# A change to a kernel

A Trainium2 kernel in raw Bass. Each change is traced through the code before it is run; then its result is given, and at the end why.

## The inputs

From the reference program:

~~~python
D_MODEL = 1024
BATCH = 1
SEQ = 512
DEPTH = 2
N_MEM = 256
RMS_EPS = 1e-6
N_SUBNORMS = 6
ML_HEADS = 4
ML_QK_DIM = D_MODEL // 2 // ML_HEADS
ML_V_DIM = D_MODEL // ML_HEADS
ML_CHUNK = 64
ML_GATE_CAP = 15.0
ML_IN_WIDTH = 2 * ML_HEADS * ML_QK_DIM + 2 * D_MODEL + 2 * ML_HEADS
SB_HEADS = 16
SB_HEAD_DIM = D_MODEL // SB_HEADS
SB_BLOCK = 128
XA_HEADS = 4
XA_HEAD_DIM = D_MODEL // XA_HEADS
D_FF = -(-8 * D_MODEL // (3 * 256)) * 256
N_ML_LAYERS = (DEPTH + 1) // 2
N_SB_LAYERS = DEPTH // 2
DEPTH_2 = 1
N_META = 16
HGRN_HEAD_V = 128
HGRN_WIDTH = D_MODEL // 2
HGRN_HEADS = HGRN_WIDTH // HGRN_HEAD_V
HGRN_EXPAND = 128
HGRN_KDIM = HGRN_HEADS * HGRN_EXPAND
CHUNK = 64
POOL_WINDOWS = (2, 4, 8, 16)
POOL_GROUPS = len(POOL_WINDOWS)
POOL_WIDTH = D_MODEL // 2
POOL_GROUP_DIM = POOL_WIDTH // POOL_GROUPS
D_FF_2 = 2816
CONV_WIDTH = 3
EPS = 1e-6
LOG_FLOOR = 1e-30
SPLITS = (HGRN_KDIM, HGRN_KDIM, HGRN_WIDTH, HGRN_WIDTH, POOL_WIDTH, D_MODEL, D_MODEL)
def setup_inputs(seed=0):
    out = dict(first_inputs(seed))
    for name, value in second_inputs(seed + 1).items():
        if name != "x":
            out[name + "_2"] = value
    return out
def setup_inputs(seed=0):
    import zlib
    import numpy as np
    out = dict(_drawn_inputs(seed))
    spreads = {}
    factors = {'ml_head_gain': 2.762,
     'meta_tokens_2': 2.862,
     'mix_norm_post_2': 3.044,
     'hgrn_out_norm_2': 5.481,
     'pool_scale_2': 4.024,
     'ffn_norm_post_2': 3.34,
     'ffn_conv_b_2': 8.0}
    for name, (base, spread) in spreads.items():
        noise = np.random.default_rng([zlib.crc32(name.encode()), seed]).standard_normal(out[name].shape)
        drawn = base * np.exp(spread * noise) if base else spread * noise
        out[name] = __import__('jax').numpy.asarray(drawn.astype(out[name].dtype))
    for name, factor in factors.items():
        out[name] = (out[name] * factor).astype(out[name].dtype)
    return out
~~~

## The kernel

This version passes the check below. Parts that the changes do not touch are left out, as marked.

~~~python
from contextlib import ExitStack
import numpy as np
import concourse.bass as bass
from concourse import mybir
from concourse.alu_op_type import AluOpType as ALU
F32 = mybir.dt.float32
F32R = mybir.dt.float32r
I32 = mybir.dt.int32
ACT = mybir.ActivationFunctionType
AX = mybir.AxisListType
P = 128
D = 1024
DT = D // P
S = 512
META = 16
N = S + META
# ... lines 17 to 24 left out
XA_H, XA_D = 4, 256
# ... lines 26 to 34 left out
VEC = {}
# ... lines 36 to 51 left out
class Signal:
    def __init__(self, sem):
        self.sem, self.n = sem, 0
    def up(self, by=1):
        self.n += by
        return self.sem, by
    def now(self):
        return self.sem, self.n
    def at(self, n):
        return self.sem, n
# ... lines 62 to 64 left out
        self.at = -(-nc.sbuf_base // 64) * 64
    def place(self, name, shape, dt=F32, over=None):
        size = 4 * int(np.prod(shape[1:]))
        at = self.at if over is None else over
# ... lines 69 to 81 left out
def shape_constants():
# ... lines 83 to 93 left out
    for n, b in enumerate(LEVELS):
# ... lines 95 to 118 left out
CUT = META + S // 2
LAST = {1: 2, 2: 1, 4: 2, 5: 1, 6: 2, 7: 1}
HALVES = [(META, CUT), (CUT, N)]
Y_HALVES = {p: [(G0 if p == 6 else META, CUT), (CUT, N)] for p in LAST}
X_HALVES = {p + 1: [({5: 0, 6: G0}.get(p, META), CUT), (CUT, N)] for p in LAST}
def counts(by_halves, whole, halved):
    at, before = 0, []
# ... lines 126 to 130 left out
ADDS = counts(Y_HALVES, 8, lambda p: 16)
Y_SUMS = counts(Y_HALVES, 8, lambda p: 8 + LAST[p])
Y_RSTDS = counts(Y_HALVES, 1, lambda p: 2)
step = lambda n, k, h=0: STEPS[n] + 8 * h + k + 1
summed = lambda n, k: 7 * n + k
added = lambda p, k, h=0: ADDS[p] + 8 * h + k + 1
POST = ["g01", "g03", "g05", "g11", "g13", "g15", "mix_post", "ffn_post"]
def build(nc, units, xT, memT, vecs_d, gates_w, gates_b, pool_w, conv_d, consts_d, masks_d, out):
    assert units.shape[0] == UNITS
    ctx = ExitStack()
    with ctx:
        pe, act, dve, pool, sp = nc.tensor, nc.scalar, nc.vector, nc.gpsimd, nc.sync
        m = Map(nc)
        sb = m.place
        sem = lambda name: Signal(ctx.enter_context(nc.semaphore(name)))
# ... lines 146 to 149 left out
        y_ffn = sb("y_ffn", [P, DT, N], F32, over=y_wide)[:, :, META:]
# ... lines 151 to 156 left out
        rstd_y = sb("rstd_y", [P, N])
# ... lines 158 to 175 left out
        ps = ctx.enter_context(nc.psum_tensor("ps", [P, 8, 512], F32))
# ... lines 177 to 180 left out
            if len(shape) == 2:
                return v.rearrange("p (a b) -> p a b", b=shape[1])
            if len(shape) == 3:
                return v.rearrange("p (a b c) -> p a b c", b=shape[1], c=shape[2])
            return v
        def halves(name, at, *shape):
            assert at + int(np.prod(shape)) <= ARENA
            v = sb(name, [P, *shape], F32R, over=arena_at + 4 * at)
# ... lines 189 to 195 stand in the diff
        SQ_SPLIT = {6: 4, 7: 6}
        X_MEAN = {6: 4}
        STEPS_BEHIND_KEY = ((), (0,), (1,), (), (2,), (3,), (), (4,))
        HI_BEFORE_SQUARE = {2: (0, 3), 3: (0, 3), 5: (0, 3), 6: (3,), 7: (1, 3)}
        UNSCALED_BEFORE_SQUARE = {1: ((0, 0), (0, 1)), 4: ((1, 0),), 5: ((1, 1),)}
        tmp = area(tmp_at, 4, N)
        const = lambda name: consts[:, slice(*CONST[name])]
        ident, ones = const("ident"), const("ones")
        col = lambda name, k: vecs[:, VEC[name] * DT + k:VEC[name] * DT + k + 1]
# ... lines 205 to 224 left out
        den = [acc[:, 0:S], rstd_y[:, 0:S]]
# ... lines 226 to 279 left out
        gate_ahead = lambda o: (area(_a, N), area(_a + N, N), acc, rstd_y)[o]
        assert _a + 2 * N <= late
        y_mix2 = area(2 * DT * N, DT, N)
        landed = [sem(f"unit_landed{j}") for j in range(LAND)]
        unit_hi, unit_lo, unit_done = sem("unit_hi"), sem("unit_lo"), sem("unit_multiplied")
        x_loaded = [sem(f"x_loaded{n}") for n in range(DT // 2)]
        vecs_loaded, consts_loaded, gates_loaded, mem_loaded, mix_loaded, stored = (
            sem(n) for n in ("vecs_loaded", "consts_loaded", "gates_loaded", "mem_loaded", "mix_loaded", "out_stored"))
        full = [sem(f"bank{b}_full") for b in range(8)]
        emptied = [sem(f"bank{b}_emptied") for b in range(8)]
        act_own, dve_own, pool_own = sem("act_own"), sem("dve_own"), sem("pool_own")
# ... lines 291 to 297 stand in the diff
        ml_og_at, ml_arg, ml_exp, ml_sq, ml_r, ml_scaled, ml_w_sum, ml_h_sq = (
            sem(n) for n in ("ml_og", "ml_args", "ml_decays", "ml_num_squared", "ml_h_rstd", "ml_h_scaled", "ml_w_summed", "ml_h_squares_added"))
        xa_max, xa_p, xa_pT_at = (sem(n) for n in ("xa_max", "xa_weights", "xa_wT_hi"))
        xa_q_hi_at, xa_q_lo_at, xa_kv_hi_at, xa_kv_lo_at = (sem(n) for n in ("xa_q_hi", "xa_q_lo", "xa_kv_hi", "xa_kv_lo"))
        hid_at, silu_at, hid_hi_at, hid_lo_at, conv_at = (sem(n) for n in ("hid", "gate_act", "hid_hi", "hid_lo", "gate_conv"))
        sb_split, sb_stacked, sb_c, sb_prefix, sb_sp, sb_lo_at, sb_a0, sb_a = (
            sem(n) for n in ("sb_split", "sb_stacked", "sb_consts", "sb_prefix", "sb_softplus", "sb_lo", "sb_weights0", "sb_weights"))
        mix_gam, mix_exp, mix_sig, mix_clip, mix_log, mix_pool, mix_g, mix_scaled, mix_gated = (
            sem(n) for n in ("mix_bound", "mix_exp", "mix_sigmoid", "mix_clipped", "mix_logs", "mix_pooled", "mix_g", "mix_scaled", "mix_gated"))
        hg_qk, hg_i, hg_arg, hg_eA, hg_eB, hg_k, hg_q, hg_sc, hg_it, hg_kt, hg_st, hg_ke, hg_o, hg_osq, hg_r, hg_end = (
            sem(n) for n in ("hg_qk", "hg_i", "hg_args", "hg_exp_k", "hg_exp_q", "hg_keys", "hg_queries", "hg_scores", "hg_i_tok",
                             "hg_k_tok", "hg_state", "hg_ends", "hg_o", "hg_o_squared", "hg_rstd", "hg_normed"))
        sg_at, z_at, b_hi_at, b_lo_at, gate_scaled = (sem(n) for n in ("sg", "z", "branch_hi", "branch_lo", "gate_scaled"))
        holder = {}
        ready_at, emptied_at, emptied_by, banks_at = {}, {}, {}, {}
        def holds(name, banks, ready):
            s = emptied[banks[0]]
            s.n += 1
            ready_at[name], emptied_at[name], emptied_by[name], banks_at[name] = ready, (s.sem, s.n), (s.sem, 1), banks
# ... lines 317 to 341 left out
        def tensor_engine():
            begun = [-1]
            def await_empty(banks):
                for b in banks:
                    if b in holder:
                        pe.wait_ge(*holder[b])
# ... lines 348 to 351 left out
            def tile(u, q, k, rhs, parts, banks, first, last, at=0):
# ... lines 353 to 355 left out
                for h, (w, which) in enumerate(((hi, 0), (hi, 1), (lo, 0))):
# ... lines 357 to 360 left out
            def output(name, o, outs, rhs, parts, banks, arrive=None, before={}):
                await_empty(banks)
                tiles = outs[o]
                for n, (uj, q, k) in enumerate(tiles):
# ... lines 365 to 375 left out
            def mean(name, sum_, parts, bank):
                for b, (c0, c1) in enumerate(parts):
                    await_empty([bank + b])
                    pe.matmul(ps[:, bank + b, 0:c1 - c0], ones, sum_[:, c0:c1], start=True, stop=True).then_inc(*full[bank + b].up())
                    holds((name, b), [bank + b], full[bank + b].now())
            def last_outputs(p, name, outs, rhs, banks_of, other_bank):
                first = DT - LAST[p]
                for h, (c0, c1) in enumerate(Y_HALVES[p]):
                    for o in range(first, DT):
                        bank = other_bank[o] if h else banks_of(o)[0]
                        await_empty([bank])
                        tiles = outs[o]
                        for n, (uj, q, k) in enumerate(tiles):
# ... lines 389 to 395 left out
                        holds((name, o, h), [bank], unit_done.at(UNIT[name] + tiles[-1][0] + 1) if h else full[bank].now())
            def half_mean(p, h):
                pe.wait_ge(*y_sum.at(Y_SUMS[p] + 8 + (LAST[p] if h else 0)))
                mean(("y", p, h), acc, [Y_HALVES[p][h]], 5)
            def last_mean():
                c0, c1 = Y_HALVES[7][1]
                pe.wait_ge(*y_sum.at(Y_SUMS[7] + 8))
                await_empty([5])
                pe.matmul(ps[:, 5, 0:c1 - c0], ones, acc[:, c0:c1], start=True, stop=False)
# ... lines 405 to 410 stand in the diff
                    if len(parts(o)) == 2:
                        return parts(o)[h], banks_of(o)[h], 0
                    c0, c1 = parts(o)[0]
                    return ((CUT, c1) if h else (c0, CUT)), banks_of(o)[0], (CUT - c0 if h else 0)
                def half_tile(o, h, k):
                    part, bank, at = place(o, h)
                    if k == 0 and (h == 0 or at == 0):
                        await_empty([bank])
# ... lines 419 to 439 left out
            def head(n, name, banks_of, abreast, part_of=None):
                parts = part_of or (lambda o: PRE[n][1])
                for o in range(abreast):
                    await_empty(banks_of(o))
# ... lines 444 to 453 left out
            def by_token(name, u_, n_blocks, between=(), bank=None, passes=None):
                between, bank = dict(between), bank or (lambda g, b: n_blocks * g + b)
                passes = passes or [(g, range(n_blocks)) for g in range(2)]
                for at, (g, blocks) in enumerate(passes):
                    units_end = all(g != g_ for g_, _ in passes[at + 1:])
                    for j in range(4):
                        u = UNIT[name] + 4 * g + j
                        for kk in range(2):
                            await_weights(u, kk)
                            k, cols = 2 * j + kk, slice(kk * 4 * P, (kk + 1) * 4 * P)
                            for b in blocks:
                                if k == 0:
                                    await_empty([bank(g, b)])
                                u_h, u_l = u_(k, b)
                                for n, (a_, w_) in enumerate(((u_h, w_hi[:, u % RING]), (u_l, w_hi[:, u % RING]), (u_h, w_lo[:, u % LAND]))):
# ... lines 469 to 480 left out
            def columns(name, r, n_blocks, bank):
                await_empty([bank])
                for b in range(n_blocks):
                    ins = pe.transpose(ps[:, bank, b * P:(b + 1) * P], r[:, b * P:(b + 1) * P], ident)
# ... lines 485 to 489 left out
            def mlstm():
# ... lines 491 to 497 left out
                await_empty([4])
                for k in range(DT):
                    for n, (g_, u_) in enumerate(((gw_hi, u_hi), (gw_hi, u_lo), (gw_lo, u_hi))):
# ... lines 501 to 505 left out
                def broadcast(h):
                    if h == 0:
                        pe.wait_ge(*ml_gate_v.at(7))
                        await_empty([2])
# ... lines 510 to 515 left out
                    for bank, sel, row in ((b, sel_all[0:4, cols], w1), (b + 1, sel_all[32:36, cols], floor_rows)):
                        if h == 0 and bank == 1:
                            pe.wait_ge(*ml_gate_s.at(7))
                        await_empty([bank])
# ... lines 520 to 522 left out
                def scores(h):
                    B0 = 3 * (h % 2)
                    await_empty([B0, B0 + 1, B0 + 2])
# ... lines 526 to 531 left out
                def denominator(h):
# ... lines 533 to 536 left out
                    pe.matmul(ps[:, B0, P:S], ones, w_sum[:, h % 2, :], start=False, stop=True,
                              skip_group_check=True).then_inc(*full[B0].up())
# ... lines 539 to 548 left out
                def square_sum(h):
                    bank = 6 + h % 2
                    await_empty([bank])
# ... lines 552 to 569 left out
                for o in range(3):
                    await_empty(four(o))
# ... lines 572 to 803 left out
            def fill(count):
                for at in range(filled[0], min(filled[0] + count, FILLERS * 6 * UT)):
                    o, half, k, n = at // (6 * UT), at // (3 * UT) % 2, at // 3 % UT, at % 3
                    u, bank, (c0, c1) = UNIT["mix_in"] + FIRST_FILLER + o, 6 + half, TWO[half]
                    if k == 0 and n == 0:
                        await_empty([bank])
# ... lines 810 to 822 left out
            def hgrn(n_pass, nt, T, first):
# ... lines 824 to 826 left out
                if n_pass == 0:
                    await_empty([6, 7])
                    fill(FILL_HEAD[n_pass])
                    await_empty(range(6))
# ... lines 831 to 887 left out
            def mix():
# ... lines 889 to 896 left out
                for o in range(GATES_AHEAD, 16):
# ... lines 898 to 900 left out
                    if o in (6, 8, 11, 14):
                        gi = (o - 5) // 3
                        pe.wait_ge(*mix_pool.at(gi + 1))
                        await_empty([6, 7])
                        for b, (c0, c1) in enumerate(GATE_PARTS):
# ... lines 906 to 925 left out
        def scalar_engine():
            table = act.preload_act_table_set
            def hi_to(n):
                while unit_hi.n < min(n, UNITS):
# ... lines 930 to 933 left out
                    act.activation(w_hi[:, u % RING, :], w_land[:, u % LAND, :], ACT.Copy).then_inc(*unit_hi.up())
            def rsqrt_mean(name, parts, width, dst, raised, last=None):
                for b, (c0, c1) in enumerate(parts):
                    act.wait_ge(*ready_at[name, b])
                    act.activation(dst[:, c0:c1], ps[:, banks_at[name, b][0], 0:c1 - c0], ACT.Ln, bias=eps[:, 0:1],
                                   scale=1.0 / width).then_inc(*emptied_by[name, b])
# ... lines 940 to 942 left out
                act.activation(dst[:, a:z] if last is None else last, dst[:, a:z], ACT.Exp, scale=-0.5).then_inc(*raised.up())
# ... lines 944 to 946 left out
            def upper_step(n, k, h=0):
# ... lines 948 to 951 left out
                else:
                    act.wait_ge(*x_new.at(added(n - 1, k, h)))
                act.activation(u_hi[:, k, a:z], x[:, k, a:z], ACT.Copy, scale=col(gain, k)).then_inc(*u_hi_at.up())
# ... lines 955 to 963 left out
            def out_and_norm(p, name, outs, y, y_parts, following, steps=None):
                first, n, a = DT - LAST[p], p + 1, y_parts[0][0]
                def copy(o, h):
                    act.wait_ge(*ready_at[name, o, h])
                    c0, c1 = Y_HALVES[p][h]
# ... lines 969 to 972 left out
                    act.activation(y[:, o, c0 - a:c1 - a], ps[:, banks_at[name, o, h][0], 0:c1 - c0], ACT.Copy).then_inc(*emptied_by[name, o, h])
                for o in range(first):
                    hi_after(name, outs, o)
                    act.wait_ge(*ready_at[name, o])
                    for (c0, c1), b in zip(y_parts, banks_at[name, o]):
                        ins = act.activation(y[:, o, c0 - a:c1 - a], ps[:, b, 0:c1 - c0], ACT.Copy)
                    ins.then_inc(*emptied_by[name, o])
                if following:
                    hi_to(UNIT[following] + LAST[p] + 2)
                for o in range(first, DT):
                    copy(o, 0)
# ... lines 984 to 998 stand in the diff
                for k in range(DT):
                    upper_step(n, k)
                    if k == (2 if LAST[p] == 2 else 3):
                        copy(DT - 1, 1)
                        hi_to(UNIT[following] + 4)
                rsqrt_mean(("y", p, 1), [Y_HALVES[p][1]], D, rstd_y, rstd_y_at, half_rstd(p, width(1)))
                for k in range(DT):
                    upper_step(n, k, 1)
                    if steps and k == 0:
                        steps()
                for k in range(DT):
                    if k in HI_BEFORE_SQUARE[n]:
                        hi_to(UNIT[following] + 5 + HI_BEFORE_SQUARE[n].index(k))
# ... lines 1012 to 1017 left out
            def unscaled(o, part):
                act.wait_ge(*ready_at["mix_in", o])
                (c0, c1), b = TWO[part], banks_at["mix_in", o][part]
                ins = act.activation(mix_dst(o)[:, c0:c1], ps[:, b, 0:c1 - c0], ACT.Copy)
                if part:
                    ins.then_inc(*emptied_by["mix_in", o])
            def first_gate():
                act.wait_ge(*ready_at["up2", 0])
                for (c0, c1), b in zip(GATE_PARTS, banks_at["up2", 0]):
                    ins = act.activation(tmp[:, 0, c0 - G0:c1 - G0], ps[:, b, 0:c1 - c0], ACT.Copy)
# ... lines 1028 to 1034 left out
            def y_out(p, name, outs, y, parts, after=lambda o: None):
                a = parts[0][0]
                for o in range(DT):
                    hi_after(name, outs, o)
                    act.wait_ge(*ready_at[name, o])
                    for (c0, c1), b in zip(parts, banks_at[name, o]):
                        ins = act.activation(y[:, o, c0 - a:c1 - a], ps[:, b, 0:c1 - c0], ACT.Copy)
                    ins.then_inc(*emptied_by[name, o])
                    after(o)
            def y_rstd(p, parts):
                rsqrt_mean(("y", p), parts, D, rstd_y, rstd_y_at, ps[:, AT_RSTD, 0:S])
            def tokens(name, b, g, v_tok):
                act.wait_ge(*ready_at[name, g, b])
                act.activation(v_tok[:, b, g * 4 * P:(g + 1) * 4 * P], ps[:, banks_at[name, g, b][0], :], ACT.Copy,
                               scale=rT[:, b:b + 1]).then_inc(*emptied_by[name, g, b])
            def mlstm():
# ... lines 1051 to 1067 left out
                act.activation(gw_hi, gw, ACT.Copy).then_inc(*ml_gw_hi.up())
# ... lines 1069 to 1075 left out
                for o in range(DT):
# ... lines 1077 to 1079 left out
                    if o == 1:
                        act.wait_ge(*emptied_at["ml_gates"])
                        act.activation(lf, rows[32:36, 1, 0:S], ACT.Copy).then_inc(*ml_gate_s.up())
# ... lines 1083 to 1089 left out
                def decays_beside(h):
                    for b in range(3):
                        act.activation(ml_w[:, h % 2, AT[b] + P:AT[b] + S - b * P], M_bc[:, h, (b + 1) * P:S], ACT.Exp,
                                       bias=uT[:, b, h:h + 1], scale=-1.0)
                def decays_diagonal(h):
                    act.wait_ge(*ml_arg.at(h + 1))
                    for a, z_ in ((AT[0], AT[0] + P), (AT[1], AT[1] + P), (AT[3], AT[2] + P)):
                        ins = act.activation(ml_w[:, h % 2, a:z_], ml_w[:, h % 2, a:z_], ACT.Exp, scale=-1.0)
                    ins.then_inc(*ml_exp.up())
                for j in range(8):
                    hi_to(UNIT["ml_v"] + j + LEAD + 1)
                    if j == 0:
# ... lines 1102 to 1104 left out
                        act.activation(w1, w1, ACT.Exp, scale=-1.0).then_inc(*ml_gate_s.up())
# ... lines 1106 to 1108 left out
                    if j == 4:
                        act.wait_ge(*ml_gate_v.at(9))
                        act.activation(floor_rows, w2, ACT.Exp, scale=-1.0).then_inc(*ml_gate_s.up())
                    if j == 6:
                        for h in range(ML_H):
                            act.wait_ge(*ready_at["ml_bc", h, 1])
                            act.activation(floor_bc[:, h, :], ps[:, banks_at["ml_bc", h, 1][0], :], ACT.Square, scale=EPS ** 0.5).then_inc(*emptied_by["ml_bc", h, 1])
# ... lines 1116 to 1128 left out
                def denominator_square(h):
# ... lines 1130 to 1133 left out
                    act.activation(d, ps[:, 3 * (h % 2), :], ACT.Square, scale=EPS ** 0.5).then_inc(*emptied_by["ml_den", h])
# ... lines 1135 to 1139 left out
                def rstd_head(h):
# ... lines 1141 to 1144 left out
                    act.activation(d, d, ACT.Exp, scale=-0.5).then_inc(*ml_r.up())
                def uppers(h):
                    for n in range(2):
                        kk = 2 * h + n
                        act.wait_ge(*ml_scaled.at(kk + 1))
                        act.activation(u_hi[:, kk, XS], ml_h[:, 2 * (h % 2) + n, :], ACT.Copy).then_inc(*o_hi_at.up())
# ... lines 1151 to 1168 left out
            def memory_steps(l, o):
                if not 3 <= o < 7:
                    return
                for k in (2 * o - 6, 2 * o - 5):
                    if k == 0:
                        act.wait_ge(*mem_loaded.at(16 * (l + 1)))
                    act.activation(m_hi[:, k, :], mem_in[:, k, :], ACT.Copy, scale=col("mem", k)).then_inc(*mem_hi_at.up())
# ... lines 1176 to 1178 left out
            def attend_memory(l):
                n = 3 * l + 1
                scale = XA_D ** -0.5
# ... lines 1182 to 1331 left out
            def evacuate(n):
                for i in range(evacuated[0], n):
                    (c0, c1), name = TWO[i % 2], ("fill", i // 2, i % 2)
                    act.wait_ge(*ready_at[name])
                    act.activation(mix_dst(FIRST_FILLER + i // 2)[:, c0:c1], ps[:, 6 + i % 2, 0:HALF], ACT.Copy).then_inc(*emptied_by[name])
                    evacuated[0] = i + 1
            def hgrn(n_pass, nt, T, c0):
# ... lines 1339 to 1348 left out
                act.activation(by_head(o_hg), iT[:, :, c0:c0 + W], ACT.Copy).then_inc(*hg_i.up())
                for n, B in enumerate(levels):
# ... lines 1351 to 1353 left out
                    act.activation(own[:, :, :, 0:hb], own[:, :, :, 0:hb], ACT.Exp, scale=-1.0).then_inc(*hg_eA.up())
                    act.activation(own[:, :, :, hb:B], own[:, :, :, hb:B], ACT.Exp).then_inc(*hg_eB.up())
# ... lines 1356 to 1361 left out
                act.activation(ee[0][:, 0:w], ee[0][:, 0:w], ACT.Exp).then_inc(*hg_eA.up())
                act.activation(decay_all[:, 0:HG_H * nt].rearrange("p (h c o) -> p h c o", h=HG_H, o=1), last, ACT.Exp)
                act.activation(by_head(ee[1]), b_, ACT.Exp).then_inc(*hg_eB.up())
                evacuate((4, 10, 17)[n_pass])
                for c in range(nt):
                    t = tiles_before + c
                    for bank, dst, raised in ((2, i_tok, hg_it), (3, k_tok, hg_kt)):
# ... lines 1369 to 1371 left out
                        act.activation(dst[0:T, :], ps[0:T, bank, :], ACT.Copy).then_inc(*raised.up())
# ... lines 1373 to 1378 left out
                if nt > 1:
                    act.activation(flat_o.rearrange("p (c m) -> p c m", c=nt), ps[:, 4:4 + nt, 0:HG_H * T], ACT.Copy).then_inc(*hg_o.up())
                else:
                    act.activation(flat_o, ps[:, 4, 0:w], ACT.Copy).then_inc(*hg_o.up())
# ... lines 1383 to 1385 left out
                for c in range(nt):
                    s0, s1 = c * HG_H * T, (c + 1) * HG_H * T
                    act.wait_ge(*ready_at["hg_ss", n_pass, c])
                    act.activation(ee[1][:, s0:s1], ps[:, 2 + c, 0:s1 - s0], ACT.Ln, bias=eps[:, 0:1], scale=1.0 / P).then_inc(*act_own.up())
                act.wait_ge(*act_own.now())
                act.activation(ee[1][:, 0:w], ee[1][:, 0:w], ACT.Exp, scale=-0.5).then_inc(*hg_r.up())
# ... lines 1392 to 1395 left out
            def mix():
                act.wait_ge(*mix_gam.at(1))
                act.activation(gam, gam, ACT.Exp).then_inc(*mix_exp.up())
                norm_end(6, "mix_in")
                for o in range(FIRST_FILLER):
                    hi_after("mix_in", PAIRS[:20], o)
                    if o == 4:
                        table("sigmoid_and_others")
                        act.wait_ge(*emptied_at["mix_in", 3])
                        act.activation(flat_hn(5), flat_hn(0), ACT.Sigmoid, scale=-1.0).then_inc(*mix_sig.up())
# ... lines 1406 to 1424 left out
                for o in range(16):
# ... lines 1426 to 1428 left out
                    if o in (2, 3):
                        for k in (2 * o - 4, 2 * o - 3):
                            act.wait_ge(*mix_gated.at(k + 1))
                            act.activation(b_hi[:, k, G0:], aT_hg[:, k, G0:], ACT.Copy).then_inc(*b_hi_at.up())
                    if o in (7, 10, 13):
                        gi = (o - 7) // 3
                        act.wait_ge(*emptied_at["pool", gi])
                        act.activation(b_hi[:, 4 + gi, G0:], vp[:, gi, G0:], ACT.Copy).then_inc(*b_hi_at.up())
                act.wait_ge(*emptied_at["pool", 3])
                act.activation(b_hi[:, 7, G0:], vp[:, 3, G0:], ACT.Copy).then_inc(*b_hi_at.up())
                for o in range(16):
                    hi_after("mix_branch", BRANCH, o)
                    if o % 2:
                        act.wait_ge(*z_at.at(o // 2 + 1))
                        act.activation(u_hi[:, o // 2, G0:], sq[:, 1, G0:], ACT.Copy).then_inc(*o_hi_at.up())
# ... lines 1444 to 1453 left out
        def vector_engine():
            def own():
                dve.wait_ge(*dve_own.now())
            def low_step(n, k, h=0):
# ... lines 1458 to 1460 left out
                dve.scalar_tensor_tensor(u_lo[:, k, a:z], x[:, k, a:z], col(gain, k), u_hi[:, k, a:z].bitcast(F32),
                                         ALU.mult, ALU.subtract).then_inc(*u_lo_at.up())
            def add(p, y, k, h=0):
                c0, c1 = Y_HALVES[p][h] if p in Y_HALVES else (META, N)
                a = G0 if p == 6 else META
                if k == 0:
                    dve.wait_ge(*rstd_y_at.at(Y_RSTDS[p] + h + 1))
                y_ = y[:, k, c0 - a:c1 - a]
                if p not in Y_HALVES:
                    addend, r = ps[:, AT_ADDEND, 0:S], ps[:, AT_RSTD, 0:S]
                else:
                    addend = half_addend(p, c1 - c0) if HALF_BANK.get(p) == 4 else y_
                    r = ps[:, LAST_RSTD, 0:c1 - c0] if p == 7 and h else half_rstd(p, c1 - c0) if p in HALF_BANK else rstd_y[:, c0:c1]
                if k and p not in Y_HALVES:
                    dve.wait_ge(*x_new.at(added(p, k - 1)))
                elif (k or h) and HALF_BANK.get(p) == 4:
                    dve.wait_ge(*x_new.now())
                dve.scalar_tensor_tensor(addend, y_, col(POST[p], k), r, ALU.mult, ALU.mult).then_inc(*dve_own.up())
                own()
                dve.tensor_tensor(x[:, k, c0:c1], x[:, k, c0:c1], addend, ALU.add).then_inc(*x_new.up())
            def square_sums(n):
                c0, c1 = PRE[n][1][0][0], N
                for k in range(1, DT):
# ... lines 1484 to 1490 left out
                    dve.tensor_tensor(sum_, sum_, s_, ALU.add).then_inc(*x_sum.up())
            def out_and_norm(p, name, y, a, w, following=True):
# ... lines 1493 to 1498 left out
                    added_up(o, 0, c0, c1)
                def squared(o, h):
                    dve.wait_ge(*y_squared_at[p, o, h])
                    added_up(o, h, *Y_HALVES[p][h])
                def added_up(o, h, c0, c1):
                    dve.tensor_tensor(acc[:, c0:c1], acc[:, c0:c1], sq[:, o % 2, c0:c1], ALU.add).then_inc(*y_sum.up())
                    dve.wait_ge(*y_sum.at(Y_SUMS[p] + o + 1 + LAST[p] * h))
                for o in range(first):
# ... lines 1507 to 1514 stand in the diff
                    if following:
                        low_step(n, DT - 1, h)
                if following:
                    square_sums(n)
            def scaled(name, o, dst, parts, scale=None):
                dve.wait_ge(*ready_at[name, o])
                for (c0, c1), b in zip(parts, banks_at[name, o]):
                    w0 = c0 - parts[0][0]
                    v, p_ = dst[:, w0:w0 + c1 - c0], ps[:, b, 0:c1 - c0]
                    if scale is None:
                        ins = dve.tensor_tensor(v, p_, rstd[:, c0:c1], ALU.mult)
                    else:
                        ins = dve.scalar_tensor_tensor(v, p_, scale, rstd[:, c0:c1], ALU.mult, ALU.mult)
# ... lines 1528 to 1538 left out
            def y_out(p, name, y, a, w, after=lambda o: None):
                dve.memset(acc[:, :], 0.0).then_inc(*dve_own.up())
                for o in range(DT):
# ... lines 1542 to 1544 left out
                    dve.tensor_tensor(acc[:, a:a + w], acc[:, a:a + w], sq[:, o % 2, 0:w], ALU.add).then_inc(*y_sum.up())
                    dve.wait_ge(*y_sum.at(Y_SUMS[p] + o + 1))
                    after(o)
            def mlstm():
# ... lines 1549 to 1565 left out
                for o in range(DT):
# ... lines 1567 to 1571 left out
                    if o == 1:
                        own()
                        dve.tensor_scalar(ig, ig, gb[0:4, 0:1], 1.0 / GATE_CAP, ALU.add, ALU.mult).then_inc(*ml_gate_v.up())
# ... lines 1575 to 1577 left out
                    if o == 3:
                        dve.tensor_scalar(lf, lf, gb[0:4, 1:2], 1.0 / GATE_CAP, ALU.add, ALU.mult).then_inc(*ml_gate_v.up())
# ... lines 1580 to 1589 left out
                for j in range(8):
# ... lines 1591 to 1594 left out
                    if j == 2:
                        dve.wait_ge(*ml_gate_v.now())
                        dve.tensor_tensor_scan(w2, ones_row(4), lf, 0.0, ALU.mult, ALU.add).then_inc(*ml_gate_v.up())
# ... lines 1598 to 1600 left out
                    if j == 3:
# ... lines 1602 to 1604 left out
                        dve.tensor_tensor(w2, w2, w1, ALU.add).then_inc(*ml_gate_v.up())
# ... lines 1606 to 1635 left out
                def mean_square(h):
# ... lines 1637 to 1639 left out
                    dve.scalar_tensor_tensor(d, ps[:, 6 + h % 2, :], 1.0 / ML_DV, d, ALU.mult, ALU.add).then_inc(*emptied_by["ml_ss", h])
                def normed(h):
                    dve.wait_ge(*ml_r.at(h + 1))
                    dve.wait_ge(*emptied_at["ml_num", h])
                    for n in range(2):
                        h_ = ml_h[:, 2 * (h % 2) + n, :]
                        dve.scalar_tensor_tensor(h_, h_, col("ml_head", 2 * h + n), den[h % 2], ALU.mult, ALU.mult).then_inc(*ml_scaled.up())
# ... lines 1647 to 1679 left out
            def attend_memory(l):
                n, p = 3 * l + 1, 3 * l
                scale = XA_D ** -0.5
                def x_step(k):
# ... lines 1684 to 1688 left out
                    if k:
# ... lines 1690 to 1692 left out
                        dve.tensor_tensor(acc[:, XS], acc[:, XS], ps[:, SQ_BANK[n] + k % 2, 0:S], ALU.add).then_inc(*x_sum.up())
# ... lines 1694 to 1981 left out
            def mix():
# ... lines 1983 to 2016 left out
                for o in (2, 0, 1, *range(3, FIRST_FILLER)):
# ... lines 2018 to 2040 left out
                    if o == 9:
                        dve.wait_ge(*mix_log.at(2))
                        dve.tensor_tensor(flat_hn(0), flat_hn(0), low_f, ALU.add).then_inc(*dve_own.up())
# ... lines 2044 to 2087 left out
                for o in range(16):
# ... lines 2089 to 2099 left out
                    if br:
                        dve.tensor_tensor(zt[:, G0:], zt[:, G0:], sq[:, 0, G0:], ALU.add).then_inc(*z_at.up())
# ... lines 2102 to 2112 left out
        def gpsimd_engine():
# ... lines 2114 to 2120 left out
            def memory_sums(l, name):
                for o in range(3, 7):
                    lo_to(UNIT[name] + o + LEAD + 1)
                    for k in (2 * o - 6, 2 * o - 5):
                        if k:
# ... lines 2126 to 2128 left out
                            pool.tensor_tensor(m_sum, m_sum, m_sq[:, k % 2, :], ALU.add).then_inc(*mem_sum_at.up())
            def hgrn(n_pass, nt, T, c0):
# ... lines 2131 to 2136 left out
                for n, B in enumerate(levels):
# ... lines 2138 to 2142 left out
                    elif n >= 2:
# ... lines 2144 to 2146 left out
            def last_squares(p, following):
                lo_to(UNIT[following] + LAST[p] + 2)
                c0, c1 = Y_HALVES[p][1]
                for o in range(DT - LAST[p], DT):
                    pool.wait_ge(*y_squared_at[p, o, 1])
                    pool.wait_ge(*y_sum.at(Y_SUMS[p] + 8 + o - (DT - LAST[p])))
                    pool.tensor_tensor(acc[:, c0:c1], acc[:, c0:c1], sq[:, o % 2, c0:c1], ALU.add).then_inc(*y_sum.up())
            def weights_sum(h):
# ... lines 2155 to 2158 left out
                pool.tensor_tensor(s_, w[:, P:S], w[:, AT[1]:AT[1] + 3 * P], ALU.add).then_inc(*pool_own.up())
                pool.wait_ge(*pool_own.now())
                pool.tensor_tensor(s_[:, P:3 * P], s_[:, P:3 * P], w[:, AT[2]:AT[2] + 2 * P], ALU.add).then_inc(*pool_own.up())
                pool.wait_ge(*pool_own.now())
                pool.tensor_tensor(s_[:, 2 * P:3 * P], s_[:, 2 * P:3 * P], w[:, AT[3]:AT[3] + P], ALU.add).then_inc(*ml_w_sum.up())
            def squares_sum(h):
# ... lines 2165 to 2167 left out
                pool.tensor_tensor(h_sq, sq[:, 0, 0:S], sq[:, 1, 0:S], ALU.add).then_inc(*ml_h_sq.up())
# ... lines 2169 to 2178 left out
            last_squares(2, "sb_q")
            memory_sums(1, "sb_out")
            last_squares(4, "up1")
            last_squares(5, "mix_in")
            lo_to(UNIT["mix_in"] + 17)
            hgrn(0, 1, META, 0)
            lo_to(UNIT["mix_in"] + 18)
            hgrn(1, 2, P, META)
            lo_to(UNIT["mix_in"] + 21)
# ... lines 2188 to 2201 stand in the diff
                    sp.wait_ge(*unit_done.at(u - LAND + 1))
                sp.dma_start(w_land[:, u % LAND, :], units[u, :, :]).then_inc(*landed[u % LAND].up(16))
            xk = xT.rearrange("(k p) n -> p k n", p=P)
            sp.dma_start(vecs[:, :], vecs_d).then_inc(*vecs_loaded.up(16))
            for n in range(DT // 2):
                if n < EARLY:
                    unit_in(n)
                sp.dma_start(x[:, 2 * n:2 * n + 2, :], xk[:, 2 * n:2 * n + 2, :]).then_inc(*x_loaded[n].up(16))
            sp.dma_start(consts[:, :], consts_d[:, 0:CONST_W]).then_inc(*consts_loaded.up(16))
            sp.dma_start(conv[:, :, :], conv_d.rearrange("p (k n) -> p k n", k=FT)).then_inc(*consts_loaded.up(16))
            def stack(i, stage):
# ... lines 2213 to 2219 left out
                for to, from_ in moves[stage]:
                    sp.dma_start(to.bitcast(F32), from_.bitcast(F32)).then_inc(*sb_stacked.up(16))
            for u in range(EARLY, UNITS):
                unit_in(u)
                early = u - UNIT["sb_v"] - 2
                if 0 <= early < 4:
                    if early == 0:
                        sp.wait_ge(*sb_split.at(SPLITS_BEFORE[1]))
                    else:
                        sp.wait_ge(*sb_stacked.now())
                    stack(0, early)
                    stack(1, early)
                if u == UNIT["sb_out"] + LAND - 1:
                    for i in range(3, SB_H // 2):
                        sp.wait_ge(*sb_split.at(SPLITS_BEFORE[i]))
                        for stage in range(2):
# ... lines 2236 to 2246 stand in the diff
            sp.wait_ge(*stored.at(2 * 16 * DT))
        tensor_engine()
        scalar_engine()
        vector_engine()
        gpsimd_engine()
        sync_engine()
def tiles_of(w, tiles):
    k, m = w.shape[0] // P, w.shape[1] // P
# ... lines 2255 to 2277 left out
def kernel(**inputs):
# ... lines 2279 to 2302 left out
    col = lambda v: v.reshape(-1, P).T
# ... lines 2304 to 2307 left out
    vecs = np.concatenate([col(v) for v in full + half], axis=1)
    conv = np.stack([col(a["ffn_conv_w_2"][0, j]) for j in range(CONV)] + [col(a["ffn_conv_b_2"][0])], axis=2)
# ... lines 2310 to 2320 left out
~~~

## The check

Each version is built for the chip and then run in the instruction-level simulator with its race detector on. The run must end, and the outputs must be finite and agree with the reference within bounds. A version can fail by a data race, a semaphore race, a deadlock, NaN or inf, wrong values, a read of memory that it has not written, or a refusal by the build. The simulator fills memory that was never written with NaN and refuses most reads of bytes that still belong to an earlier tile. The race detector takes semaphore waits and drains, with what follows from them, as order. Queue order serves between TensorE's matmuls and transposes, except in the row-tile case below; on another engine it does not order a compute instruction's write after an earlier compute instruction's read, whatever the distance. It also counts as data races, when nothing orders them, two engines on one PSUM bank and 32-partition quadrant, reads included; two matmuls from different row tiles of one tiling mode into one bank and quadrant; and two Pool instructions in which different Q7 cores both read or both write the same 16 partitions, the cores being counted from each operand's start partition. A wait on an engine's compute instruction covers its earlier compute instructions. Most reads of SBUF or PSUM bytes last written under another tensor's name are refused, padding included.

## Change 1, to the kernel above

~~~diff
--- before.py
+++ after.py
@@ -189,7 +189,11 @@
             return v[(slice(None),) * (1 + len(shape))]
         AT_RSTD, AT_ADDEND = 5, 4
         HALF_BANK = {1: 4, 2: 4, 4: 4, 5: 4, 6: 6, 7: 4}
-        TAIL, BESIDE_TAIL, LAST_RSTD = (4, 5, 6), (0, 1, 2, 3, 7), 6
+        LAST_RSTD = 6
+        POOL_FIRST, POOL_LAST = (6, 7), (5, 6)
+        DVE_FIRST, DVE_LAST = (0, 1, 2, 3, 4, 5), (3, 7)
+        SUMMED_BY_PE, PRODUCT_ON_POOL = (0, 1, 4, 2), 4
+        tail_place = lambda n: ps[:, n // 2, S // 2 * (n % 2):S // 2 * (n % 2) + S // 2]
         half_rstd = lambda p, w: ps[:, HALF_BANK[p], 0:w]
         half_addend = lambda p, w: ps[:, HALF_BANK[p], S // 2:S // 2 + w]
         SQ_BANK = {0: 5, 1: 6, 4: 6, 2: 5, 3: 5, 5: 5}
@@ -291,7 +295,8 @@
         eps_set = sem("eps_set")
         x_new, u_hi_at, u_lo_at, x_sq, x_sum, rstd_at = (sem(n) for n in ("x_new", "u_hi", "u_lo", "x_squared", "x_summed", "rstd"))
         y_sum, rstd_y_at, y_sq = sem("y_summed"), sem("rstd_y"), sem("y_squared")
-        tail_gain, tail_rstd, tail_scaled, tail_x = (sem(n) for n in ("tail_y_gained", "tail_rstd", "tail_y_scaled", "tail_x"))
+        tail_gain, tail_rstd, tail_scaled, tail_x, tail_product, tail_sum, tail_out = (sem(n) for n in (
+            "tail_y_gained", "tail_rstd", "tail_y_scaled", "tail_x", "tail_product", "tail_sum", "tail_sum_out"))
         mem_hi_at, mem_lo_at, mem_sq_at, mem_sum_at, rstd_m_at = (sem(n) for n in ("mem_hi", "mem_lo", "mem_squared", "mem_summed", "rstd_mem"))
         o_hi_at, o_lo_at = sem("mixed_hi"), sem("mixed_lo")
         ml_gate_v, ml_gate_s, ml_gw_hi, ml_gw_lo = (sem(n) for n in ("ml_gate_dve", "ml_gate_act", "ml_gw_hi", "ml_gw_lo"))
@@ -405,6 +410,16 @@
                 pe.wait_ge(*y_sq.at(2 * sum(LAST.values())))
                 pe.matmul(ps[:, 5, 0:c1 - c0], ones, sq[:, (DT - 1) % 2, c0:c1], start=False, stop=True).then_inc(*full[5].up())
                 holds((("y", 7, 1), 0), [5], full[5].now())
+                await_empty([0, 1])
+                for n, k in enumerate(SUMMED_BY_PE):
+                    pe.matmul(tail_place(n), ident, x[:, k, c0:c1], start=n % 2 == 0, stop=False, skip_group_check=True)
+                for n, k in enumerate(SUMMED_BY_PE):
+                    if k == PRODUCT_ON_POOL:
+                        pe.wait_ge(*tail_scaled.at(len(POOL_FIRST) + 1))
+                    else:
+                        pe.wait_ge(*tail_product.at(k + 1))
+                    pe.matmul(tail_place(n), ident, y_ffn[:, k, c0 - META:c1 - META], start=False, stop=True,
+                              skip_group_check=True).then_inc(*tail_sum.up())
             def half_head(n, name, banks_of, abreast, part_of=None):
                 parts, (early, all_) = part_of or (lambda o: PRE[n][1]), abreast
                 def place(o, h):
@@ -984,15 +999,24 @@
                 width = lambda h: Y_HALVES[p][h][1] - Y_HALVES[p][h][0]
                 rsqrt_mean(("y", p, 0), [Y_HALVES[p][0]], D, rstd_y, rstd_y_at, half_rstd(p, width(0)) if p in HALF_BANK else None)
                 if not following:
+                    c0, c1 = Y_HALVES[p][0]
+                    act.activation(rstd_y[:, c0:c1], rstd_y[:, c0:c1], ACT.Exp, scale=-0.5).then_inc(*tail_rstd.up())
+                    for k in POOL_FIRST:
+                        v = y[:, k, c0 - a:c1 - a]
+                        ins = act.activation(v, v, ACT.Copy, scale=col(POST[p], k))
+                    ins.then_inc(*tail_gain.up())
                     c0, c1 = Y_HALVES[p][1]
                     act.wait_ge(*y_sum.at(Y_SUMS[p] + 8))
-                    for k in TAIL:
+                    for k in (PRODUCT_ON_POOL, *POOL_LAST):
                         v = y[:, k, c0 - a:c1 - a]
                         ins = act.activation(v, v, ACT.Copy, scale=col(POST[p], k))
                     ins.then_inc(*tail_gain.up())
                     copy(DT - 1, 1)
                     rsqrt_mean(("y", p, 1), [Y_HALVES[p][1]], D, rstd_y, rstd_y_at, ps[:, LAST_RSTD, 0:c1 - c0])
                     act.activation(rstd_y[:, c0:c1], rstd_y[:, c0:c1], ACT.Exp, scale=-0.5).then_inc(*tail_rstd.up())
+                    for n, k in enumerate(SUMMED_BY_PE):
+                        act.wait_ge(*tail_sum.at(n + 1))
+                        act.activation(x[:, k, c0:c1], tail_place(n), ACT.Copy).then_inc(*tail_out.up())
                     return
                 if LAST[p] == 2:
                     copy(DT - 2, 1)
@@ -1507,8 +1531,19 @@
                     square(o, emptied_at[name, o], a, a + w)
                 for o in range(first, DT):
                     squared(o, 0)
+                if not following:
+                    for k in DVE_FIRST:
+                        add(p, y, k, 0)
+                    c0, c1 = Y_HALVES[p][1]
+                    dve.wait_ge(*rstd_y_at.at(Y_RSTDS[p] + 2))
+                    for k in range(3):
+                        v = y[:, k, c0 - a:c1 - a]
+                        dve.scalar_tensor_tensor(v, v, col(POST[p], k), ps[:, LAST_RSTD, 0:c1 - c0], ALU.mult, ALU.mult).then_inc(*tail_product.up())
+                    for k in DVE_LAST:
+                        add(p, y, k, 1)
+                    return
                 for h in range(2):
-                    for k in BESIDE_TAIL if p == 7 and h else range(DT):
+                    for k in range(DT):
                         add(p, y, k, h)
                         if following and k:
                             low_step(n, k - 1, h)
@@ -2188,14 +2223,24 @@
             hgrn(2, 2, P, META + 2 * P)
             last_squares(6, "up2")
             lo_to(UNITS)
-            c0, c1 = Y_HALVES[7][1]
+            def tail_product_of(k, h):
+                c0, c1 = Y_HALVES[7][h]
+                v = y_ffn[:, k, c0 - META:c1 - META]
+                pool.tensor_tensor(v, v, rstd_y[:, c0:c1], ALU.mult).then_inc(*tail_scaled.up())
+            def tail_block(k, h):
+                c0, c1 = Y_HALVES[7][h]
+                tail_product_of(k, h)
+                pool.wait_ge(*tail_scaled.now())
+                pool.tensor_tensor(x[:, k, c0:c1], x[:, k, c0:c1], y_ffn[:, k, c0 - META:c1 - META], ALU.add).then_inc(*tail_x.up())
             pool.wait_ge(*tail_gain.at(1))
             pool.wait_ge(*tail_rstd.at(1))
-            for n, k in enumerate(TAIL):
-                v = y_ffn[:, k, c0 - META:c1 - META]
-                pool.tensor_tensor(v, v, rstd_y[:, c0:c1], ALU.mult).then_inc(*tail_scaled.up())
-                pool.wait_ge(*tail_scaled.at(n + 1))
-                pool.tensor_tensor(x[:, k, c0:c1], x[:, k, c0:c1], v, ALU.add).then_inc(*tail_x.up())
+            for k in POOL_FIRST:
+                tail_block(k, 0)
+            pool.wait_ge(*tail_gain.at(2))
+            pool.wait_ge(*tail_rstd.at(2))
+            tail_product_of(PRODUCT_ON_POOL, 1)
+            for k in POOL_LAST:
+                tail_block(k, 1)
         def sync_engine():
             def unit_in(u):
                 if u >= LAND:
@@ -2236,11 +2281,13 @@
                             sp.wait_ge(*sb_stacked.now())
                             stack(i, stage)
             for h, (c0, c1) in enumerate(Y_HALVES[7]):
-                for k in (0, 4, 1, 2, 5, 3, 7, 6) if h else range(DT):
-                    if h and k in TAIL:
-                        sp.wait_ge(*tail_x.at(TAIL.index(k) + 1))
+                for k in (0, 1, 4, 2, 3, 5, 7, 6) if h else (0, 1, 6, 2, 3, 7, 4, 5):
+                    if h and k in SUMMED_BY_PE:
+                        sp.wait_ge(*tail_out.at(SUMMED_BY_PE.index(k) + 1))
+                    elif k in (POOL_FIRST, POOL_LAST)[h]:
+                        sp.wait_ge(*tail_x.at(len(POOL_FIRST) * h + (POOL_FIRST, POOL_LAST)[h].index(k) + 1))
                     elif h:
-                        sp.wait_ge(*x_new.at(ADDS[7] + DT + BESIDE_TAIL.index(k) + 1))
+                        sp.wait_ge(*x_new.at(ADDS[7] + len(DVE_FIRST) + DVE_LAST.index(k) + 1))
                     else:
                         sp.wait_ge(*x_new.at(added(7, k)))
                     sp.dma_start(out[k * P:(k + 1) * P, c0 - META:c1 - META], x[:, k, c0:c1]).then_inc(*stored.up(16))
~~~

### Trace

1. The hunks, in order.
- Constants: `TAIL` and `BESIDE_TAIL` go. `POOL_FIRST=(6,7)`, `POOL_LAST=(5,6)`, `DVE_FIRST=(0..5)`, `DVE_LAST=(3,7)`, `SUMMED_BY_PE=(0,1,4,2)`, `PRODUCT_ON_POOL=4` and `tail_place(n)` in PSUM banks 0 and 1 come in.
- Semaphores: `tail_product`, `tail_sum`, `tail_out` are added.
- TensorE `last_mean`: eight identity matmuls into `tail_place(0..3)`, reading `x` and `y_ffn`.
- ScalarE: a second exponential into `rstd_y` for half 0, gains on y blocks 6 and 7 of half 0, gains on 4, 5, 6 of half 1, and four copies from `tail_place(n)` to `x`.
- VectorE: for p=7, adds 0..5 of half 0, products 0..2 of half 1, adds 3 and 7 of half 1.
- Pool: blocks 6, 7 of half 0, product 4 of half 1, blocks 5, 6 of half 1.
- SP: new store order and waits.

2. Shapes. `META=16`, `S=512`, `CUT=272`, `N=528`. The halves of p=7 are (16,272) and (272,528), each 256 wide. `tail_place(0)` is bank 0 columns 0:256, `tail_place(1)` bank 0 columns 256:512, `tail_place(2)` bank 1 columns 0:256, `tail_place(3)` bank 1 columns 256:512. Widths match, and every output stays within one bank.

3. Do the written-bits give the right sums? Place 0 has `start=True`: it clears bank 0's bits and overwrites its columns. Place 1 has `start=False`, finds clear bits and overwrites. Bank 1 goes the same way. All four x matmuls come before any y matmul, and the later ones have `start=False` on set bits, so they add. The Trainium skill's PSUM page allows this form: `first_mm` once per bank and quadrant, with disjoint columns. Values come out as x + product.

4. Who orders the operands of those matmuls? For n=0,1,3 (k=0,1,2) TensorE waits `tail_product.at(k + 1)`, that is 1, 2, 3, and VectorE raises it once per k in `range(3)`. For n=2 (k=4) it waits `tail_scaled.at(3)`. Pool raises `tail_scaled` to 1 and 2 for blocks 6 and 7 of half 0, and to 3 for block 4. The x columns 272:528 were last written by VectorE's p=6 adds, before its p=7 squares, and TensorE has waited on `y_sum` at `Y_SUMS[7] + 8`. These close.

5. Do the half-0 gains overwrite y before it is squared? ScalarE reaches them after `rsqrt_mean(("y", p, 0), ...)`, which waits for the mean matmul. That matmul waited for `y_sum` at `Y_SUMS[7] + 8`, covering all eight squares of half 0. Blocks 6 and 7 are therefore finished with. VectorE's half-0 adds touch only blocks 0..5.

6. Half-0 `rstd_y`: the added exponential works in place on columns 16:272 after the PSUM exponential read them. It is the instruction pair already present for columns 272:528. The lines of `rsqrt_mean` that order the pair are partly left out, so no finding is based on it. Pool reads those columns after `tail_rstd.at(1)`. The later Ln writes only 272:528, which is disjoint.

7. VectorE, half 1. `add` waits on the reciprocal root only for k=0, and `DVE_LAST` has no 0. The explicit `dve.wait_ge(*rstd_y_at.at(Y_RSTDS[p] + 2))` precedes the products and both adds, so bank 6 is written in time. Each instruction has one PSUM input: bank 6 for the products, bank 6 and then the addend in bank 4 for the adds. The addend's reuse waits on `x_new.now()`. Block 7 of half 1 is copied by ScalarE before it raises that root. This closes.

8. Pool. `tail_gain` goes 1 then 2, and `tail_rstd` 1 then 2, with matching waits. Operands are all in SBUF, which Pool may access. Blocks 5 and 6 of half 1 are apart from 0, 1, 2, 4, 3 and 7 on the other engines. Nothing collides.

9. SP counts. Half 0: k=0..5 wait `ADDS[7]+k+1`, and k=6, 7 wait `tail_x` 1 and 2. Half 1: 0, 1, 4, 2 wait `tail_out` 1..4; 3 and 7 wait `ADDS[7]+7` and `+8`; 5 and 6 wait `tail_x` 3 and 4. VectorE raises `x_new` eight times in p=7 (6+2), and Pool raises `tail_x` four times. Final stores number 16, as `2 * 16 * DT` demands.

10. Can the engines wait on each other for ever? TensorE waits on products, which need ScalarE's half-1 root. ScalarE issues that before waiting on `tail_sum.at(1)`. The mean matmul it needs is issued before the new ones. `await_empty([0, 1])` waits for copies out of earlier outputs, and even the last copy of an output, `copy(DT - 1, 1)`, precedes ScalarE's `tail_sum` waits. No cycle appears.

11. Are TensorE and ScalarE ever on the same bank unordered? TensorE issues
`pe.matmul(tail_place(n), ident, y_ffn[...], start=False, stop=True, ...).then_inc(*tail_sum.up())`
for n=0, 1, 2, 3. ScalarE runs `act.wait_ge(*tail_sum.at(n + 1))` and then copies `tail_place(n)` to x.
- n=0: the wait is for `tail_sum` 1, and the read is of bank 0, columns 0:256. TensorE's next step waits only on `tail_product.at(2)`, raised by VectorE, and then writes bank 0, columns 256:512.
- TensorE's wait does not depend on `tail_out`. ScalarE's wait for 1 does not cover the second matmul, which raises 2.
- All 128 partitions are involved, so every quadrant is shared.

12. Does anything else order that pair? `tail_out` is waited on only by SP, and `tail_product` comes from VectorE, which does not wait on ScalarE's copy. The columns are disjoint, but the PSUM page says that a TensorE write and a ScalarE read on one bank and quadrant collide even at disjoint columns, and the check counts this as a data race. So bank 0 is exposed between n=0's copy and n=1's matmul.

13. Bank 1 repeats it. The copy of `tail_place(2)` waits for `tail_sum` 3, and n=3's matmul waits only on `tail_product.at(3)`, which may already have been met when n=2 finishes. That matmul then runs directly after n=2's, right beside ScalarE's read of bank 1.

14. Weighing. Counts, sums, store waits and gains hold. The one fault is the missing order between ScalarE's reads of places 0 and 2 and TensorE's writes of places 1 and 3 in the same banks. It is absent from the semaphore order whatever the timing. The values themselves would be right, so the forecast is a report of a PSUM bank conflict, first on bank 0.

Verdict before the run: it fails with a data race (chance of passing: 7 in 100).

### Result

The version failed with a data race.

~~~text
PsumBankConflict: PSUM bank conflict (core 0): Activation READ(ps) and the earlier PE WRITE(ps) both use PSUM bank 0, partitions 0-31, and nothing orders them: the earlier instruction is PE instruction #12462 and engine Activation is only synchronized with PE instructions through #12461.
Prior Instruction I-14328 :  PE Matmult wait:S[tail_product]>=2 out=[dt.float32@ps_set+256:[[4096, 128], [1, 256]]] in=[dt.float32@y_ffn_52_set+800:[[4224, 128], [1, 256]], dt.float32@consts_61_set:[[512, 128], [1, 128]]] start_tensor_calc=False stop_tensor_calc=True tile_size=(128, 128) tile_position=(0, 0)  update:S[tail_sum]++1
Current Instruction I-17202 : ACT Activation wait:S[tail_sum]>=1 out=[dt.float32@x_49_set+272:[[4224, 128], [1, 256]]] in=[dt.float32@ps_set:[[4096, 128], [1, 256]], 0, 1, 0] func=ActivationFunctionType.Copy  update:S[tail_sum_out]++1
~~~

## Trying a fix

Steps 11 to 13 found it: Activation's read of bank 0 under `tail_sum` >= 1 knows PE through #12461, while the second y matmul, #12462, writes `ps` +256 after only `tail_product` >= 2. ScalarE must wait for both sums of a bank, which also mends bank 1.

~~~diff
--- before.py
+++ after.py
@@ -1016,5 +1016,5 @@
                     act.activation(rstd_y[:, c0:c1], rstd_y[:, c0:c1], ACT.Exp, scale=-0.5).then_inc(*tail_rstd.up())
                     for n, k in enumerate(SUMMED_BY_PE):
-                        act.wait_ge(*tail_sum.at(n + 1))
+                        act.wait_ge(*tail_sum.at(n // 2 * 2 + 2))
                         act.activation(x[:, k, c0:c1], tail_place(n), ACT.Copy).then_inc(*tail_out.up())
                     return
~~~

The four waits become 2, 2, 4, 4, so each copy follows the last TensorE write into its bank, and no later matmul writes there. TensorE raises exactly four and never waits on `tail_out`, so no cycle arises. The space, the store counts and the values stay as they were. The remaining risk is a second fault in the rewritten tail that the bank conflict hid, likely around the half-0 exponential or the in-place gains, whose helper lines are partly left out. Chance of passing: 86 in 100.

The patched version passed the check.

The run confirms that waits of 2, 2, 4, 4 remove the race; the patched version was not run on a chip. It cures the fault. It gives up the overlap of the copies of places 0 and 2 with the matmuls into places 1 and 3. "ScalarE must wait" is too strong: TensorE could wait on `tail_out` before writing places 1 and 3. Bank 1's gap was mended too, but no run reported it.

## Why change 1 failed

The deciding rule is that two engines' accesses to one bank and quadrant need an order even at disjoint columns. It stands in the check and in the Trainium skill's PSUM page. Before the change these lines had no such pair: the tail had no identity matmuls and no copies out of `tail_place`, and the outputs above hand their banks back through `await_empty`. By that page a chip is harmed where the accesses overlap: `PSUM_COLLISION`, and wrong data for the reader.

The trace in hindsight. The forecast was right. Step 11 decided it, and step 12 confirmed that `tail_out` reaches only SP. Step 14's "The values themselves would be right" holds for the arithmetic alone: on a chip, where the two accesses overlap, ScalarE's copy can read wrong data. Recounted: eight `x_new` raises (6+2), four `tail_x`, and 16 stores raising 256, which is `2 * 16 * DT`.

Step 6 rested on left-out lines of `rsqrt_mean`. Step 10 did not establish which copy is the last out of banks 0 and 1, since the value of `other_bank` is not printed. Step 5 assumed the unseen call of `half_mean`.

The patched version's pass in the simulator bears out the conclusions of steps 5 and 6, along with the operand order and the store counts, because these lines are unchanged in it. For step 10 it shows that no deadlock arises and that `await_empty([0, 1])` frees both banks in time, not which copy is the last.

To carry over. When a change packs several matmul outputs into one PSUM bank on the same 32-partition quadrant and another engine drains each as it finishes, check that the next matmul into that bank and quadrant waits for the drain, or that the drain waits for the last matmul there; disjoint columns do not separate them.
